# A change to a kernel

A Trainium2 kernel in raw Bass. Each change is traced through the code before it is run; then its result is given, and at the end why.

## The inputs

From the reference program:

~~~python
D_MODEL = 1024
BATCH = 1
SEQ = 512
DEPTH = 4
CTX_LEN = 256
GRID_W = 64
N_MIXERS = 3
EPS = 1e-6
GDN_HEAD_DIM = 128
GDN_QK_HEADS = D_MODEL // GDN_HEAD_DIM
GDN_V_HEADS = 2 * GDN_QK_HEADS
GDN_KEY_DIM = GDN_QK_HEADS * GDN_HEAD_DIM
GDN_VAL_DIM = GDN_V_HEADS * GDN_HEAD_DIM
GDN_CONV_DIM = 2 * GDN_KEY_DIM + GDN_VAL_DIM
GDN_IN_DIM = GDN_CONV_DIM + GDN_VAL_DIM + 4 * GDN_V_HEADS
GDN_CONV_WIDTH = 4
GDN_CHUNK = 64
LRU_WIDTH = D_MODEL
LRU_BLOCKS = 8
LRU_BLOCK = LRU_WIDTH // LRU_BLOCKS
LRU_CONV_WIDTH = 4
LRU_C = 8.0
ATT_HEAD_DIM = 64
ATT_Q_HEADS = D_MODEL // ATT_HEAD_DIM
ATT_KV_HEADS = ATT_Q_HEADS // 4
ATT_GROUP = ATT_Q_HEADS // ATT_KV_HEADS
ATT_Q_DIM = ATT_Q_HEADS * ATT_HEAD_DIM
ATT_KV_DIM = ATT_KV_HEADS * ATT_HEAD_DIM
ATT_IN_DIM = 2 * ATT_Q_DIM + 2 * ATT_KV_DIM
ATT_WINDOW = 128
ATT_BLOCK = 128
ROPE_BASE = 10000.0
N_GDN_LAYERS = (DEPTH + 2) // 3
N_LRU_LAYERS = (DEPTH + 1) // 3
N_ATT_LAYERS = DEPTH // 3
~~~

The reference program's inputs, by name, type and shape:

~~~text
x: float32 [1, 512, 1024]
c: float32 [1, 1024]
ctx: float32 [1, 256, 1024]
c_ctx: float32 [1024]
ada_w: float32 [4, 1024, 3072]
ada_b: float32 [4, 3072]
norm_pre: float32 [4, 1024]
norm_post: float32 [4, 1024]
gdn_w_in: float32 [2, 1024, 6208]
gdn_conv_w: float32 [2, 4, 4096]
gdn_a_log: float32 [2, 2, 16]
gdn_dt_bias: float32 [2, 2, 16]
gdn_g_norm: float32 [2, 128]
gdn_w_out: float32 [2, 2048, 1024]
lru_w_in: float32 [1, 1024, 2048]
lru_conv_w: float32 [1, 4, 1024]
lru_conv_b: float32 [1, 1024]
lru_w_ra: float32 [1, 2, 8, 128, 128]
lru_b_ra: float32 [1, 2, 1024]
lru_w_ri: float32 [1, 2, 8, 128, 128]
lru_b_ri: float32 [1, 2, 1024]
lru_lam: float32 [1, 2, 1024]
lru_w_out: float32 [1, 1024, 1024]
att_w_in: float32 [1, 1024, 2560]
att_sinks: float32 [1, 16]
att_w_out: float32 [1, 1024, 1024]
~~~

## The kernel

This version passes the check below. Parts that the changes do not touch are left out, as marked.

~~~python
from contextlib import ExitStack
import numpy as np
import concourse.bass as bass
from concourse import mybir
F32 = mybir.dt.float32
U32 = mybir.dt.uint32
BF16 = mybir.dt.bfloat16
ACT = mybir.ActivationFunctionType
ALU = mybir.AluOpType
AX = mybir.AxisListType
ds = bass.ds
D = 1024
P = 128
KD = D // P
SEQ, CTX = 512, 256
T = CTX + SEQ
NT = T // P
CT = CTX // P
DEPTH = 4
EPS = 1e-6
# ... lines 21 to 27 left out
LNEXP = "natural_log_exp_and_others"
BIG = 1e30
LAYERS_RUN = DEPTH
def shape_constants():
    r = np.arange(P)
    ident = np.eye(P)
    ones = np.ones((P, P))
# ... lines 35 to 52 left out
    for lv in range(LEVELS):
        blk = r >> lv
        for par in range(2):
            cols = blk[blk % 2 == par]
# ... lines 57 to 60 left out
class Sig:
    def __init__(self, env, name, per=1, step=1, loops=1):
        if name not in env.counted:
            sem = env.ctx.enter_context(env.nc.semaphore(name))
            env.counted[name] = [sem, per * step]
            env.raised.append((sem, per * step))
        entry = env.counted[name]
        self.sem, self.base = entry
        self.per, self.step, self.n = per, step, 0
        entry[1] += loops * per * step
    def at(self, h, k=None):
        k = self.per if k is None else k
        return h * (self.per * self.step) + (self.base + k * self.step)
    def next(self, h):
        self.n = self.n % self.per + 1
        return self.at(h, self.n)
def hold(env, eng):
    eng.sem_inc(env.held, 1)
# ... lines 79 to 83 left out
def build(nc, a):
    ctx = ExitStack()
    with ctx:
        env = Env()
        env.raised = []
        env.nc, env.ctx, env.a, env.counted = nc, ctx, a, {}
        sb = lambda n, s, d=F32: ctx.enter_context(nc.sbuf_tensor(n, s, d))
        env.cst = sb("cst", [P, CST_W])
        env.mask = sb("mask", [P, MASK_W], U32)
        env.vec = sb("vec", [P, 5, P])
        env.mod = sb("mod", [P, DEPTH, 24, 2])
        env.amul = sb("amul", [P, DEPTH, KD, 2])
        env.gmul = sb("gmul", [P, DEPTH, KD, 2])
        env.stat = sb("stat", [P, 8, 16])
        env.epsc = sb("epsc", [P, 4])
        env.identb = sb("identb", [P, P], BF16)
        env.x = sb("x", [P, NT, D])
        env.hT = sb("hT", [P, KD, T])
        env.W = sb("W", [P, 6, KD, P])
        arena_bytes = (nc.sbuf_bytes_remaining() if callable(nc.sbuf_bytes_remaining) else nc.sbuf_bytes_remaining) - 256
        arena_bytes = arena_bytes // 64 * 64
        env.arena_w = arena_bytes // 4
        env.arena = sb("arena", [P, env.arena_w])
        env.ps = ctx.enter_context(nc.psum_tensor("ps", [P, 8, 512], F32))
        env.ident, env.ones, env.upper, env.lower, env.cap_f, env.cap_b, env.perm = (
            env.cst[:, i * P:(i + 1) * P] for i in range(7))
        env.cos, env.sin = (env.cst[:, 7 * P + i * SEQ:7 * P + (i + 1) * SEQ] for i in range(2))
        env.band = env.cst[:, 7 * P + 2 * SEQ:]
        env.m4 = env.mask[:].rearrange("p (two l c) -> p two l c", two=2, l=LEVELS)
        env.held = ctx.enter_context(nc.semaphore("held"))
# ... lines 114 to 121 stand in the diff
            elif l % 3 == 1:
                phases.append(lru_phase(env, l))
# ... lines 124 to 130 stand in the diff
                    eng.sem_inc(sem, first)
            for n, ph in enumerate(phases):
                if kind in ph:
                    ph[kind](eng)
                if n + 1 < len(phases):
# ... lines 136 to 173 left out
def start_phase(env):
    a = env.a
    v = carve(env, ADA_ARENA)
    env.ada_wsem = [Sig(env, f"ada_w{i}", 1, 16, DEPTH) for i in range(ADA_CHUNKS)]
# ... lines 178 to 184 left out
    turned = Sig(env, "vec_turned", 1)
    dve_s = Sig(env, "start_dve", 4)
    act_s = Sig(env, "start_act", 2)
    def sync(sp):
        sp.dma_start(env.cst[:], a["cst"]).then_inc(loaded.sem, 16)
        sp.dma_start(env.mask[:], a["mask"]).then_inc(loaded.sem, 16)
        sp.dma_start(env.x[:, 0:CT, :], a["ctx"].rearrange("o (t p) d -> p (o t) d", p=P)).then_inc(loaded.sem, 16)
        sp.dma_start(env.x[:, CT:NT, :], a["x"].rearrange("o (t p) d -> p (o t) d", p=P)).then_inc(loaded.sem, 16)
        sp.wait_ge(cleared.sem, cleared.at(0))
        for name, blk, row, n in loads:
            src = flat_dram(a[name]).rearrange("(r q) -> r q", q=P)
            for i in range(0, n, P):
                m = min(P, n - i)
                sp.dma_start(v.rows[row:row + m, blk + i // P, :], src[i:i + m, :]).then_inc(loaded.sem, 16)
        for c in range(ADA_CHUNKS):
            ada_load(env, sp, v, env.ada_wsem, slice(0, 1), c)
    def vector(dve):
        dve.memset(v.rows, 0.0).then_inc(cleared.sem, 1)
        dve.wait_ge(turned.sem, turned.at(0))
        dve.tensor_copy(env.vec[:, 0:4, :], env.ps[:, 0, :].rearrange("p (a b) -> p a b", a=4)).then_inc(dve_s.sem, 1)
        dve.wait_ge(dve_s.sem, dve_s.next(0))
        dve.tensor_copy(env.vec[:, 4, :], env.ps[:, 1, 0:P]).then_inc(dve_s.sem, 1)
        dve.wait_ge(dve_s.sem, dve_s.next(0))
        dve.tensor_copy(env.identb[:], env.ident).then_inc(dve_s.sem, 1)
        dve.wait_ge(dve_s.sem, dve_s.next(0))
        dve.memset(env.epsc[:, 0:1], EPS).then_inc(dve_s.sem, 1)
        dve.wait_ge(dve_s.sem, dve_s.next(0))
        dve.memset(env.epsc[:, 1:2], EPS * P)
        dve.memset(env.epsc[:, 2:3], 0.0)
        dve.memset(env.epsc[:, 3:4], 1.0)
# ... lines 215 to 219 left out
    def scalar(act):
        act.wait_ge(dve_s.sem, dve_s.at(0))
        c = env.vec[:, 0, 0:16]
        act.activation(c, c, ACT.Silu).then_inc(act_s.sem, 1)
        act.wait_ge(act_s.sem, act_s.next(0))
        act.copy(env.stat[:, 0, 0:16], c).then_inc(act_s.sem, 1)
    return dict(sync=sync, vector=vector, tensor=tensor, scalar=scalar)
# ... lines 227 to 247 left out
    def sync(sp):
        with sp.Fori(0, DEPTH - 1) as h:
            for c in range(NCH):
                sp.wait_ge(used.sem, used.at(h, c + 1))
                hold(env, sp)
                ada_load(env, sp, v, wsem, ds(h + 1, 1), c)
# ... lines 254 to 273 left out
    def scalar(act):
        with act.Fori(0, DEPTH) as h:
            for c in range(NCH):
                act.wait_ge(used.sem, used.at(h, c + 1))
                act.wait_ge(summed.sem, summed.at(h, c + 1 - 2))
                act.copy(v.part[:, c % 2], env.ps[:, c % 2, :]).then_inc(kept.sem, 1)
                act.wait_ge(kept.sem, kept.next(h))
# ... lines 281 to 288 left out
        bias = env.vec[:, 1, ADAB_ROW:ADAB_ROW + 96].rearrange("p (l n) -> p l n", l=DEPTH)
# ... lines 290 to 305 left out
    return dict(sync=sync, tensor=tensor, scalar=scalar, vector=vector)
def norm_phase(env, l):
# ... lines 308 to 313 left out
    ssq, var, std, rstd = (env.stat[:, i, 0:NT] for i in range(4))
    def scalar(act):
        for t in range(NT):
            act.activation(v.junk[:, t % 2], env.x[:, t], ACT.Square, accum_out=env.stat[:, 0, t:t + 1]).then_inc(sq.sem, 1)
            act.wait_ge(sq.sem, sq.next(0))
        act.wait_ge(dv.sem, dv.at(0, 1))
        act.activation(std, var, ACT.Sqrt).then_inc(sq.sem, 1)
        act.wait_ge(sq.sem, sq.next(0))
        for k in range(KD):
            act.wait_ge(tr.sem, tr.at(0, 2 * k + 2))
            act.activation(env.hT[:, k, CTX:T], env.ps[:, 2 * (k % 2) + 1, :], ACT.Identity,
                           bias=env.mod[:, l, k, 0:1], scale=env.amul[:, l, k, 0:1]).then_inc(ev_l.sem, 1)
            act.wait_ge(ev_l.sem, ev_l.next(0))
    def vector(dve):
        dve.wait_ge(sq.sem, sq.at(0, NT))
        dve.tensor_scalar(var, ssq, 1.0 / D, EPS, ALU.mult, ALU.add).then_inc(dv.sem, 1)
        dve.wait_ge(dv.sem, dv.next(0))
        dve.wait_ge(sq.sem, sq.at(0, NT + 1))
        dve.reciprocal(rstd, std).then_inc(dv.sem, 1)
        dve.wait_ge(dv.sem, dv.next(0))
        for t in range(NT):
            dve.tensor_scalar(v.xn[:, t], env.x[:, t], env.stat[:, 3, t:t + 1], None, ALU.mult).then_inc(dv.sem, 1)
            dve.wait_ge(dv.sem, dv.next(0))
        for k in range(KD):
            dve.wait_ge(tr.sem, tr.at(0, 2 * k + 1))
            dve.tensor_scalar(env.hT[:, k, 0:CTX], env.ps[:, 2 * (k % 2), 0:CTX], env.amul[:, l, k, 1:2],
                              env.mod[:, l, k, 1:2], ALU.mult, ALU.add).then_inc(ev_c.sem, 1)
            dve.wait_ge(ev_c.sem, ev_c.next(0))
# ... lines 342 to 351 left out
    return dict(scalar=scalar, vector=vector, tensor=tensor)
# ... lines 353 to 360 left out
        mm = pe.matmul(env.ps[:, b, 0:t1 - t0], env.ones, src[:, t0:t1], start=True, stop=True)
# ... lines 362 to 372 left out
class Seq:
    def __init__(self, env, name, keys, step=1, inner=None):
        if name not in env.counted:
            sem = env.ctx.enter_context(env.nc.semaphore(name))
            env.counted[name] = [sem, step]
            env.raised.append((sem, step))
        entry = env.counted[name]
        self.name, self.keys = name, list(keys)
        self.sem, self.base, self.step, self.n = entry[0], entry[1], step, 0
        self.place = {key: i for i, key in enumerate(self.keys)}
        self.units = {key[0] for key in self.keys} if inner is None else set(inner)
        entry[1] += step * len(self.keys)
    def at(self, *key):
        if key not in self.place:
            assert key[0] not in self.units, (self.name, key)
            return self.base
        return self.base + self.step * (self.place[key] + 1)
    def up(self, *key):
        assert self.keys[self.n] == key, (self.name, self.keys[self.n], key)
        self.n += 1
        return self.sem, self.step
GU = 2 * GH
# ... lines 395 to 406 stand in the diff
            cost = COST[use[0]] if use[0] in COST else COST[use[1]] if use[0] in "XVZ" else ((1,), (2,))[int(use[1])]
            hi = len(cost) if hi is None else hi
            if lo == 0:
                before[n, use] = (b, last_in.get(b))
                last_in[b] = (n, use)
            first = CT if use == "G0" and short else lo
# ... lines 413 to 425 stand in the diff
                add(use, bank)
                bank = 13 - bank
        spent, goal, at = 0.0, 0.0, 0
# ... lines 429 to 435 stand in the diff
            plan[n, p] = here
            done[n, p] = [use for use, i, k in here if i == k - 1]
            uses += [(n, use) for use in done[n, p]]
        assert at == len(steps)
    return plan, done, uses, before
def gdn_phase(env, l, j):
    a = env.a
    last = l == DEPTH - 1
    LO = CTX if last else 0
    w_in = a["gdn_w_in"][j]
    NEG, KDEC, DCH = range(3)
# ... lines 447 to 453 left out
    QKD = [[v.QKD[2 * u + d] for d in range(2)] for u in range(2)]
    qdw = env.W[:, 3:6].rearrange("p a b c -> p (a b c)").rearrange("p (i c n) -> p i c n", i=4, c=NT)
    QD = [[qdw[:, 2 * u + d] for d in range(2)] for u in range(2)]
    plan, done, uses, before = fill_plan(last)
    U = range(GU)
    SLOTS = range(-2, GU + 1)
    TILES = range(-2, 2 * GH - 2)
    BOTH = range(2)
    seq = lambda name, keys, step=1: Seq(env, "gdn_" + name, keys, step)
    t_w = seq("t_w", [("w",)], 16)
    t_ld = seq("t_ld", [(k,) for k in ("dt0", "dt1", "al0", "al1")], 16)
    t_set = seq("t_set", [(k,) for k in ("sgn", "neg", "zero", "wpad", "r1", "r0f", "r0b", "pad", "xb0", "xb1", "el", "er", "erm0", "erm1", "off", "nid",
                                         "capf", "capb", "hot0", "hot1")])
    t_pad = seq("t_pad", [("w",)])
    t_mm = seq("t_mm", [(k,) for k in ("rows", "turn", "total")])
    t_dve = seq("t_dve", [(k,) for k in ("z0", "z1", "abs", "pos", "sp", "g", "gcf", "gcb", "lnb", "hi", "r1", "mid", "r2", "low", "tok0", "tok1",
                                         "kd0", "kd1", "kt0", "kt1", "neg")])
    t_act = seq("t_act", [(k,) for k in ("al", "e1", "l1", "eg", "neg0", "neg1", "kdec", "dch0", "dch1")])
# ... lines 472 to 476 left out
    eg = seq("eg", [(m, d) for m in U for d in BOTH], 16)
    st = seq("st", [(m,) for m in U], 16)
    ad = Seq(env, "gdn_fill_done", uses, inner=range(GU - 2))
    aev = Seq(env, "gdn_fill_kept", uses, inner=range(GU - 2))
# ... lines 481 to 501 left out
    xrs = seq("x_rs", [(n,) for n in TILES])
# ... lines 503 to 515 left out
    ZC, KC_, QC, VC = 4096, 1024, 0, 2048
# ... lines 517 to 527 left out
    def unit(d, c):
# ... lines 529 to 533 left out
    def cols(c):
        return slice(c * P, (c + 1) * P)
    def padcols(c):
        o = PAD_AT[0] + c * P if c < CT else PAD_AT[1] + (c - CT) * P
        return slice(o, o + P)
    tab = v.table.rearrange("p (k c d) n -> p k c d n", k=3, c=NT)
    R0, R1, R2, R3, R4, R5 = (flat(t) for t in (MF[0], MF[1], MT[0], MT[1], NAT[0], NAT[1]))
    tokT = QKD[0][0]
    parts = [flat(QKD[1][i // 2])[:, 384 * (i % 2):384 * (i % 2) + 384].bitcast(BF16) for i in range(3)]
# ... lines 543 to 548 stand in the diff
        wk = w_in.rearrange("(k p) n -> p k n", p=P)
# ... lines 550 to 573 left out
        sp.wait_ge(t_act.sem, t_act.at("eg"))
# ... lines 575 to 582 left out
        for n in SLOTS:
            m = n + 1
            if 0 <= m < GU:
                sp.wait_ge(ro.sem, ro.at(m - 2, NT - 1, 1))
                sp.wait_ge(qdd.sem, qdd.at(m - 1, 1))
                for d in BOTH:
                    sp.dma_start(flat(QD[m % 2][d]), a["rows"][d, m].partition_broadcast(P)).then_inc(*eg.up(m, d))
            if 0 <= m and m + 1 < GU:
                sp.wait_ge(ad.sem, ad.at(n, "E3"))
                load_el(m + 1)
            if n + 1 in TILES:
                sp.wait_ge(ad.sem, ad.at(n, "X1"))
                load_x(n + 1)
            if n - 1 in U:
# ... lines 597 to 624 stand in the diff
            if starts and prev:
                pe.wait_ge(aev.sem, aev.at(*prev))
            if use[0] == "E":
                d, half = part // 2, part % 2
# ... lines 629 to 728 left out
        def scan(m, p):
            s = p // 3 if p != 1 else 0
            for d in BOTH:
# ... lines 732 to 745 left out
                else:
                    pe.wait_ge(rve.sem, rve.at(m, s, d, "v" if out_at(s) else "k"))
                    if s < NT - 1:
                        if s == 0:
                            pe.wait_ge(aev.sem, aev.at(m // 2 * 2 - 1, "k1"))
# ... lines 751 to 758 left out
                    pe.matmul(ps[:, 4 + d, 3 * P:4 * P], v.V[:, d], QKD[m % 2][d][:, c], start=(s == 0),
# ... lines 760 to 765 stand in the diff
                    scan(n, p)
                for use, i, steps in plan[n, p]:
                    fill(n, use, i, steps)
    def scalar(act):
        ps = env.ps
        hold(env, act)
        act.preload_act_table_set(LNEXP)
        act.wait_ge(t_ld.sem, t_ld.at("al1"))
        act.activation(alc, alc, ACT.Exp).then_inc(*t_act.up("al"))
        act.wait_ge(t_dve.sem, t_dve.at("abs"))
# ... lines 776 to 794 stand in the diff
            three = ps[:, b, 0:384].rearrange("p (c n) -> p c n", n=P)
            padded = slice(PAD_AT[part % 2], PAD_AT[part % 2] + t1 - t0)
            act.wait_ge(ad.sem, ad.at(n, use))
            if use[0] == "E":
                d, half = part // 2, part % 2
                act.wait_ge(ro.sem, ro.at(m - 2, NT - 1, d))
                act.activation(QKD[m % 2][d][:, 3 * half:3 * half + 3], three, ACT.Exp).then_inc(*aev.up(n, use))
            elif use[0] == "X":
                act.wait_ge(convx.sem, convx.at(n - 1, 3))
                act.copy(v.pad[:, 0, padded], src).then_inc(*aev.up(n, use))
            elif use[0] == "V":
                act.wait_ge(convv.sem, convv.at(m - 1, 3))
                act.wait_ge(ad.sem, ad.at(n - 1, "t1"))
# ... lines 808 to 850 left out
        def values(m, s):
            for d in BOTH:
                c = chunk(d, s)
                act.wait_ge(rv.sem, rv.at(m, s, d))
                if s < NT - 1:
                    act.activation(v.VK[:, d], ps[:, 4 + d, P:2 * P], ACT.Copy,
                                   scale=sc_col(KDEC, c, m, d)).then_inc(*rve.up(m, s, d, "k"))
                if out_at(s):
                    act.copy(v.V[:, d], ps[:, 4 + d, P:2 * P]).then_inc(*rve.up(m, s, d, "v"))
        def silu_x(n):
            h = (n + 2) // 2
            act.wait_ge(convx.sem, convx.at(n, 3))
            act.wait_ge(ad.sem, ad.at(n - 1, "G1"))
            if n % 2 == 0:
                act.wait_ge(ad.sem, ad.at(n - 1, "k1"))
# ... lines 866 to 868 left out
            for i, (t0, t1) in enumerate(PARTS):
# ... lines 870 to 873 left out
        def silu_v(m):
            act.wait_ge(convv.sem, convv.at(m, 3))
            for i, (t0, t1) in enumerate(PARTS):
                act.activation(v.pad[:, 1, PAD_AT[i]:PAD_AT[i] + t1 - t0], v.acc[:, 1, t0 + 2 * i:t1 + 2 * i],
# ... lines 878 to 886 stand in the diff
                    values(n, p // 3)
                if p == 9 and n in TILES:
                    silu_x(n)
                if p == 11:
                    hold(env, act)
                    act.preload_act_table_set(LNEXP)
# ... lines 893 to 896 left out
    def vector(dve):
        ps = env.ps
        dve.memset(sgn, 1.0).then_inc(*t_set.up("sgn"))
# ... lines 900 to 924 left out
        dve.tensor_copy(hot[:, 1], env.ident[:, 0:1].broadcast_to([P, P])).then_inc(*t_set.up("hot1"))
# ... lines 926 to 935 left out
        dve.tensor_tensor(R0, R0, R1, ALU.add).then_inc(*t_dve.up("sp"))
        dve.wait_ge(t_dve.sem, t_dve.at("sp"))
# ... lines 938 to 943 left out
        dve.tensor_copy(R2[64:P], R0[64:P]).then_inc(*t_dve.up("lnb"))
        dve.wait_ge(t_dve.sem, t_dve.at("lnb"))
# ... lines 946 to 954 left out
        dve.wait_ge(t_mm.sem, t_mm.at("turn"))
        dve.tensor_copy(tokT[:, 0:4], ps[:, 2, :].rearrange("p (c n) -> p c n", n=P)).then_inc(*t_dve.up("tok0"))
        dve.tensor_copy(tokT[:, 4:6], ps[:, 3, 0:2 * P].rearrange("p (c n) -> p c n", n=P)).then_inc(*t_dve.up("tok1"))
        dve.wait_ge(t_dve.sem, t_dve.at("tok1"))
# ... lines 959 to 961 left out
        dve.wait_ge(t_mm.sem, t_mm.at("total"))
# ... lines 963 to 966 left out
        dve.wait_ge(t_act.sem, t_act.at("dch1"))
        dve.tensor_scalar(tab[:, NEG], tab[:, NEG], -1.0, None, ALU.mult).then_inc(*t_dve.up("neg"))
        dve.wait_ge(t_dve.sem, t_dve.at("neg"))
# ... lines 970 to 979 left out
        def levels(m, p):
# ... lines 981 to 983 left out
                    dve.wait_ge(aev.sem, aev.at(m - 1, ("E1", "E3")[d]))
                    dve.tensor_tensor(NAT[d], v.KK, QKD[m % 2][d], ALU.mult).then_inc(*natd.up(m, d))
            elif p < 15:
                lv = (p - 2) // 2
                s = 1 << lv
                for d in BOTH:
                    wide = lambda t: t.rearrange("p (b s) -> p b s", s=s).unsqueeze(1).broadcast_to([P, NT, 64 // s, s])
                    bank = lambda b: ps[:, b, 0:384].rearrange("p (c b s) -> p c b s", c=NT, s=s)
# ... lines 992 to 1016 left out
                    dve.wait_ge(aev.sem, aev.at(m - 1 if m % 2 == 0 else m - 2, "G1"))
                    c = LO // P
                    dve.tensor_tensor(QKD[m % 2][d][:, c:NT], QKD[m % 2][d][:, c:NT], v.QK[:, c:NT], ALU.mult).then_inc(*qkd.up(m, d))
        def scan(m, p):
            s = p // 3
            for d in BOTH:
# ... lines 1023 to 1027 left out
                else:
# ... lines 1029 to 1037 left out
                    if s == LO // P and d == 0:
                        dve.wait_ge(st.sem, st.at(m - 2))
# ... lines 1040 to 1043 left out
        def finish(m):
            ot = v.OT[:, m % 2, LO:T]
            dve.wait_ge(ors.sem, ors.at(m))
# ... lines 1047 to 1053 stand in the diff
            for p in range(POS):
                if p == 0 and n % 2 and m in U:
                    dve.wait_ge(aev.sem, aev.at(n - 1, "G1"))
# ... lines 1057 to 1061 left out
                if p == 7 and n in TILES:
                    h = (n + 2) // 2
                    dve.wait_ge(aev.sem, aev.at(n, "X1"))
                    dve.wait_ge(sx.sem, sx.at(n - 1, 1))
                    conv(0, h + (8 if n % 2 == 0 else 0), convx, n, q_from(n))
# ... lines 1067 to 1073 stand in the diff
                    t = v.k if n % 2 == 0 else v.q
                    dve.wait_ge(xrs.sem, xrs.at(n))
                    lo = q_from(n)
                    dve.tensor_tensor(t[:, lo:T], t[:, lo:T], v.sq[:, lo:T], ALU.mult).then_inc(*nrm.up(n))
    def gpsimd(pool):
        pool.wait_ge(t_set.sem, t_set.at("hot1"))
        pool.wait_ge(t_dve.sem, t_dve.at("neg"))
        idb = env.ident.unsqueeze(1).broadcast_to([P, NT, P])
# ... lines 1082 to 1115 left out
    return dict(sync=sync, tensor=tensor, scalar=scalar, vector=vector, gpsimd=gpsimd)
def lru_phase(env, l):
# ... lines 1118 to 1122 left out
    seq = lambda name, keys, step=1: Seq(env, "lru_" + name, keys, step)
    per = lambda *inner: [(n,) + k for n in N for k in inner]
# ... lines 1125 to 1130 left out
    st = seq("st", per(*one), 16)
# ... lines 1132 to 1150 left out
    def sync(sp):
        w_in = a["lru_w_in"][j].rearrange("(k p) n -> p k n", p=P)
        gw = (a["lru_w_ra"][j], a["lru_w_ri"][j])
        def load_u(n):
            sp.dma_start(env.W[:, n % 2], w_in[:, :, U0 + n * P:U0 + (n + 1) * P]).then_inc(*wu.up(n))
        def load_z(n):
            sp.dma_start(env.W[:, 2 + n % 2], w_in[:, :, n * P:(n + 1) * P]).then_inc(*wz.up(n))
        def load_g(n):
            for g in range(4):
                sp.dma_start(v.gw[n % 2][:, g], gw[g % 2][g // 2, n]).then_inc(*wg.up(n, g))
        load_u(0)
        load_z(0)
        load_g(0)
        for n in N:
            if n + 1 < LRU_N:
                sp.wait_ge(ud.sem, ud.at(n))
                load_u(n + 1)
                sp.wait_ge(zd.sem, zd.at(n))
                load_z(n + 1)
                sp.wait_ge(gd.sem, gd.at(n, 3))
                load_g(n + 1)
            if n >= 1:
                sp.wait_ge(og.sem, og.at(n - 1, 1))
                sp.wait_ge(st.sem, st.at(n - 2))
                sp.dma_start(a["scratch"][n - 1], v.gt[(n - 1) % 2]).then_inc(*st.up(n - 1))
        sp.wait_ge(og.sem, og.at(LRU_N - 1, 1))
        sp.wait_ge(st.sem, st.at(LRU_N - 2))
        sp.dma_start(a["scratch"][LRU_N - 1], v.gt[(LRU_N - 1) % 2]).then_inc(*st.up(LRU_N - 1))
        sp.wait_ge(st.sem, st.at(LRU_N - 1))
    def tensor(pe):
        ps = env.ps
# ... lines 1182 to 1204 left out
        ps = env.ps
# ... lines 1206 to 1313 left out
    def gpsimd(pool):
        for n in N:
            for d in range(2):
                pool.wait_ge(sig.sem, sig.at(n, 2 * d + 1, 1))
                for i, (t0, t1) in enumerate(PARTS):
                    x = v.i[n % 2][:, d, t0:t1]
                    pool.tensor_tensor(x, x, u_part(n, i), ALU.mult).then_inc(*iu.up(n, d, i))
    return dict(sync=sync, tensor=tensor, scalar=scalar, vector=vector, gpsimd=gpsimd)
# ... lines 1322 to 1328 left out
        steps = [(use, i, c) for use in ATT_USES for i, c in enumerate(ATT_COST.get(use, ATT_COST.get(use[-1])))]
        last = {use: max(i for u, i, c in steps if u == use) for use in ATT_USES}
        each = sum(c for _, _, c in steps) / ATT_STEP
        spent, goal, at = 0.0, 0.0, 0
# ... lines 1333 to 1345 left out
def att_phase(env, l):
# ... lines 1347 to 1354 left out
    seq = lambda name, keys, step=1: Seq(env, "att_" + name, keys, step)
# ... lines 1356 to 1360 left out
    before = {}
    for g in G:
        for i, use in enumerate(ATT_USES):
# ... lines 1364 to 1377 left out
    st = seq("st", [(g,) for g in G], 16)
    ad = seq("fill_done", [(g, use) for g in G for use in ATT_USES])
    aev = seq("fill_act", [(g, use) for g in G for use in ATT_USES if use not in on_dve])
# ... lines 1381 to 1396 left out
    QC, KC, VC, ZC = 0, 1024, 1280, 1536
# ... lines 1398 to 1444 left out
        ps = env.ps
# ... lines 1446 to 1529 left out
    def scalar(act):
        ps = env.ps
# ... lines 1532 to 1549 left out
        def exps(p):
# ... lines 1551 to 1553 left out
            for i in range(2):
# ... lines 1555 to 1559 left out
                act.activation(v.s[n % 2][:, r, 0:w], pair_cols(w, i), ACT.Exp, bias=v.nm[:, n % 2, r:r + 1],
                               accum_out=v.sums[:, n % 2, r:r + 1]).then_inc(*ex.up(p, i))
# ... lines 1562 to 1580 left out
        ps = env.ps
# ... lines 1582 to 1643 left out
    def gpsimd(pool):
        for g in G:
            k = v.k[g % 2][:, CTX:T]
            pool.wait_ge(dev.sem, dev.at(g, "kp"))
            pool.tensor_tensor(k, k, v.rot, ALU.add).then_inc(*rad.up(g, "k"))
            for u in range(2):
                q = v.q[g % 2][:, u, CTX:T]
                pool.wait_ge(ad.sem, ad.at(g, f"qp{u}"))
                pool.tensor_tensor(q, q, env.cos, ALU.mult).then_inc(*cosd.up(g, u))
                pool.wait_ge(dev.sem, dev.at(g, f"qp{u}"))
# ... lines 1654 to 1659 stand in the diff
    KC = 16 if name == "gdn" else 8
# ... lines 1661 to 1762 stand in the diff
def kernel(**inputs):
# ... lines 1764 to 1768 left out
    for name in _INS:
        arrays[f"in_{name}"] = np.ascontiguousarray(inputs[name])
        aps[name] = nc.dram_tensor(f"in_{name}", arrays[f"in_{name}"].shape, F32, kind="ExternalInput").ap()
    for name, arr, dt in (("cst", cst, F32), ("mask", mask, U32)):
        arrays[f"in_{name}"] = arr
        aps[name] = nc.dram_tensor(f"in_{name}", arr.shape, dt, kind="ExternalInput").ap()
    aps["rows"] = nc.dram_tensor("decay_rows", (2, 16, T), F32).ap()
    aps["split"] = nc.dram_tensor("decay_split", (2, 16, 6, T), BF16).ap()
    aps["scratch"] = nc.dram_tensor("gated", (16, P, T), F32).ap()
    aps["out"] = nc.dram_tensor("out_0", (1, SEQ, D), F32, kind="ExternalOutput").ap()
    build(nc, aps)
    return _run(nc, [arrays], core_ids=[0]).results[0]["out_0"]
~~~

## The check

Each version is built for the chip and then run in the instruction-level simulator with its race detector on. The run must end, and the outputs must be finite and agree with the reference within bounds. A version can fail by a data race, a semaphore race, a deadlock, NaN or inf, wrong values, a read of memory that it has not written, or a refusal by the build. The simulator fills memory that was never written with NaN and refuses most reads of bytes that still belong to an earlier tile.

## Change 1, to the kernel above

~~~diff
--- before.py
+++ after.py
@@ -114,8 +114,8 @@
         env.bar = ctx.enter_context(nc.semaphore("phase_done"))
         phases = [start_phase(env), ada_phase(env)]
         gdn_i = 0
+        phases.append(norm_phase(env, 0))
         for l in range(LAYERS_RUN):
-            phases.append(norm_phase(env, l))
             if l % 3 == 0:
                 phases.append(gdn_phase(env, l, gdn_i))
                 gdn_i += 1
@@ -124,7 +124,6 @@
             else:
                 phases.append(att_phase(env, l))
             phases.append(out_phase(env, l))
-        phases.append(store_phase(env))
         def run(kind, eng):
             if kind == "gpsimd":
                 for sem, first in env.raised:
@@ -395,12 +394,14 @@
 POS = 20
 FILL = (8, 7, 3, 6, 4, 4, 5, 6, 2, 6, 4, 4, 5, 6, 2, 2, 6, 4, 2, 99)
 AFTER = {"x": 12, "G": 16, "k": 16, "t": 16}
+FIRST = {"X0": 0, "X1": 1, "V0": 2, "V1": 4, "Z0": 6, "Z1": 8, "x0": 12, "x1": 12, "G0": 16, "G1": 16}
 SPLIT = {2: (0, 6, 8), 4: (0, 3, 5, 7, 8), 6: (0, 2, 4, 5, 6, 7, 8)}
 COST = {"E": (0.5, 0.15, 0.15, 0.15), "0": (1,) * 8, "1": (2,) * 8, "G": (0.52,) * 3, "t": (0.26,) * 3, "k": (0.26,) * 3}
 def fill_plan(last):
     plan, done, uses, before, last_in = {}, {}, [], {}, {}
     for n in range(-2, GU + 1):
         unit, tile = 0 <= n + 1 < GU, n < 2 * GH - 2
+        fresh = unit and n >= 0
         short = last and n % 2 == 1
         steps, bank = [], 6
         def add(use, b, lo=0, hi=None):
@@ -413,13 +414,15 @@
             steps.extend((use, i, len(cost), cost[i]) for i in range(first, hi))
         order = [f"E{i}" for i in range(4)] * unit + (["X1"] if short else ["X0", "X1"]) * tile
         order += (["o1"] if last else ["o0", "o1"]) * (0 <= n - 1 < GU)
-        order += ["V0", "V1"] * unit + (["x1"] if short else ["x0", "x1"]) * tile + ["Z0"] * (unit and not last)
+        order += ["V0", "V1"] * fresh + (["x1"] if short else ["x0", "x1"]) * tile + ["Z0"] * (fresh and not last)
+        if n == -2:
+            order = ["X0", "X1", "V0", "V1"] + ["Z0"] * (not last) + ["Z1", "x0", "x1"]
         for use in order:
             add(use, bank)
             bank = 13 - bank
         small = ["G0", "G1"] * tile + ["k0", "k1"] * (tile and n % 2) + ["t0", "t1"] * unit
         for i, use in enumerate(small):
-            if unit:
+            if fresh:
                 add("Z1", bank, *SPLIT[len(small)][i:i + 2])
                 add(use, 13 - bank)
             else:
@@ -429,7 +432,8 @@
         for p in range(POS):
             goal += FILL[p]
             here = []
-            while at < len(steps) and spent < goal and p >= AFTER.get(steps[at][0][0], 0):
+            least = (lambda use: FIRST[use]) if n == -2 else (lambda use: AFTER.get(use[0], 0))
+            while at < len(steps) and (spent < goal or n == -2) and p >= least(steps[at][0]):
                 here.append(steps[at][:3])
                 spent += steps[at][3]
                 at += 1
@@ -543,6 +547,8 @@
     hot = QKD[0][1]
     sgn, dtc, alc = (env.stat[:, 6, i:i + 1] for i in range(3))
     wraw, wpad = env.W[:, 3, :, 0:64], env.W[:, 4]
+    def vz(n):
+        return -2 if n == -1 else n
     def q_from(n):
         return CTX if last and n % 2 else 0
     def sync(sp):
@@ -597,28 +603,32 @@
                 sp.wait_ge(og.sem, og.at(n - 1, 1))
                 sp.dma_start(a["scratch"][n - 1][:, LO:T], v.OT[:, (n - 1) % 2, LO:T]).then_inc(*st.up(n - 1))
             if 0 <= m and m + 1 < GU:
-                sp.wait_ge(ad.sem, ad.at(n, "V1"))
+                sp.wait_ge(ad.sem, ad.at(vz(n), "V1"))
                 load_v(m + 1)
-                sp.wait_ge(ad.sem, ad.at(n, "Z1"))
+                sp.wait_ge(ad.sem, ad.at(vz(n), "Z1"))
                 load_z(m + 1)
         sp.wait_ge(st.sem, st.at(GU - 1))
     def tensor(pe):
         ps = env.ps
         pe.wait_ge(t_pad.sem, t_pad.at("w"))
         project(pe, env, 4, (0, 1)).then_inc(*t_mm.up("rows"))
-        pe.wait_ge(t_dve.sem, t_dve.at("lnb"))
-        for c in range(NT):
-            mm = pe.transpose(ps[:, 2 + c // 4, cols(c % 4)], R2[:, cols(c)], env.ident)
-        mm.then_inc(*t_mm.up("turn"))
-        pe.wait_ge(t_dve.sem, t_dve.at("tok1"))
-        pe.wait_ge(t_set.sem, t_set.at("hot1"))
-        for d in BOTH:
-            mm = pe.matmul(ps[:, 4 + d, 0:NT * 16], hot[:, d], tokT[:, :, 32 * d:32 * d + 16], start=True, stop=True)
-        mm.then_inc(*t_mm.up("total"))
-        pe.wait_ge(t_act.sem, t_act.at("dch1"))
-        pe.wait_ge(t_dve.sem, t_dve.at("neg"))
+        def table(p):
+            if p == 3:
+                pe.wait_ge(t_dve.sem, t_dve.at("lnb"))
+                for c in range(NT):
+                    mm = pe.transpose(ps[:, 2 + c // 4, cols(c % 4)], R2[:, cols(c)], env.ident)
+                mm.then_inc(*t_mm.up("turn"))
+            if p == 5:
+                pe.wait_ge(t_dve.sem, t_dve.at("tok1"))
+                pe.wait_ge(t_set.sem, t_set.at("hot1"))
+                for d in BOTH:
+                    mm = pe.matmul(ps[:, 4 + d, 0:NT * 16], hot[:, d], tokT[:, :, 32 * d:32 * d + 16], start=True, stop=True)
+                mm.then_inc(*t_mm.up("total"))
+            if p == POS - 1:
+                pe.wait_ge(t_act.sem, t_act.at("dch1"))
+                pe.wait_ge(t_dve.sem, t_dve.at("neg"))
         def fill(n, use, i, steps):
-            m, part = n + 1, int(use[1])
+            m, part = max(n + 1, 0), int(use[1])
             b, prev = before[n, use]
             t0, t1 = PARTS[part % 2]
             starts = i == 0 or (use == "G0" and q_from(n) and i == CT)
@@ -760,6 +770,8 @@
                               stop=True).then_inc(*ro.up(m, s, d))
         for n in SLOTS:
             for p in range(POS):
+                if n == -2:
+                    table(p)
                 if n + 1 in U and p >= 2:
                     levels(n + 1, p)
                 if n in U and 1 <= p <= 17:
@@ -776,19 +788,23 @@
         act.activation(R1, R1, ACT.Exp, scale=-1.0).then_inc(*t_act.up("e1"))
         act.wait_ge(t_act.sem, t_act.at("e1"))
         act.activation(R1, R1, ACT.Ln, bias=env.epsc[:, 3:4]).then_inc(*t_act.up("l1"))
-        act.wait_ge(t_dve.sem, t_dve.at("gcb"))
-        act.activation(R5[0:64], R2[0:64], ACT.Exp).then_inc(*t_act.up("eg"))
-        act.wait_ge(t_dve.sem, t_dve.at("tok1"))
-        for d in BOTH:
-            act.activation(tab[:, NEG, :, d], tokT[:, :, 32 * d:32 * d + 16], ACT.Exp).then_inc(*t_act.up(f"neg{d}"))
-        act.wait_ge(t_dve.sem, t_dve.at("kt1"))
-        act.activation(tab[:, KDEC], tab[:, KDEC], ACT.Exp).then_inc(*t_act.up("kdec"))
-        for d in BOTH:
-            act.activation(tab[:, DCH, :, d], ps[:, 4 + d, 0:NT * 16].rearrange("p (c n) -> p c n", n=16),
-                           ACT.Exp).then_inc(*t_act.up(f"dch{d}"))
-        act.wait_ge(t_act.sem, t_act.at("dch1"))
+        def table(p):
+            if p == 2:
+                act.wait_ge(t_dve.sem, t_dve.at("gcb"))
+                act.activation(R5[0:64], R2[0:64], ACT.Exp).then_inc(*t_act.up("eg"))
+            if p == 4:
+                act.wait_ge(t_dve.sem, t_dve.at("tok1"))
+                for d in BOTH:
+                    act.activation(tab[:, NEG, :, d], tokT[:, :, 32 * d:32 * d + 16], ACT.Exp).then_inc(*t_act.up(f"neg{d}"))
+            if p == 6:
+                act.wait_ge(t_dve.sem, t_dve.at("kt1"))
+                act.activation(tab[:, KDEC], tab[:, KDEC], ACT.Exp).then_inc(*t_act.up("kdec"))
+                for d in BOTH:
+                    act.activation(tab[:, DCH, :, d], ps[:, 4 + d, 0:NT * 16].rearrange("p (c n) -> p c n", n=16),
+                                   ACT.Exp).then_inc(*t_act.up(f"dch{d}"))
+                act.wait_ge(t_act.sem, t_act.at("dch1"))
         def keep(n, use):
-            m, part = n + 1, int(use[1])
+            m, part = max(n + 1, 0), int(use[1])
             b = before[n, use][0]
             t0, t1 = PARTS[part % 2]
             src = ps[:, b, 0:t1 - t0]
@@ -878,9 +894,12 @@
                                ACT.Silu).then_inc(*sv.up(m, i))
         for n in SLOTS:
             m = n + 1
-            hold(env, act)
-            act.preload_act_table_set(LNEXP)
+            if n > -2:
+                hold(env, act)
+                act.preload_act_table_set(LNEXP)
             for p in range(POS):
+                if n == -2:
+                    table(p)
                 if m in U and p >= 1:
                     levels(m, p)
                 if n in U and p % 3 == 1 and p <= 16:
@@ -1047,7 +1066,7 @@
             dve.scalar_tensor_tensor(ot, ot, env.vec[:, 1, GN_ROW + j:GN_ROW + j + 1], v.sq[:, LO:T],
                                      ALU.mult, ALU.mult).then_inc(*og.up(m, 0))
             dve.wait_ge(og.sem, og.at(m, 0))
-            dve.wait_ge(aev.sem, aev.at(m - 1, "Z1"))
+            dve.wait_ge(aev.sem, aev.at(vz(m - 1), "Z1"))
             dve.tensor_tensor(ot, ot, v.sz[:, m % 2, LO:T], ALU.mult).then_inc(*og.up(m, 1))
         for n in SLOTS:
             m = n + 1
@@ -1067,7 +1086,7 @@
                 if p == 9 and n - 1 in U:
                     finish(n - 1)
                 if p == 13 and m in U:
-                    dve.wait_ge(aev.sem, aev.at(n, "V1"))
+                    dve.wait_ge(aev.sem, aev.at(vz(n), "V1"))
                     dve.wait_ge(sv.sem, sv.at(m - 1, 1))
                     conv(1, 16 + m, convv, m, 0)
                 if p == 15 and n in TILES:
@@ -1654,6 +1673,9 @@
                 pool.wait_ge(cosd.sem, cosd.at(g, u))
                 pool.tensor_tensor(q, q, v.rot, ALU.add).then_inc(*rad.up(g, u))
     return dict(sync=sync, tensor=tensor, scalar=scalar, vector=vector, gpsimd=gpsimd)
+OUT_AHEAD = 2
+OUT_TURN = {(2, 3): 0, (3, 1): 1, (3, 3): 2, (4, 2): 3, (5, 2): 4}
+OUT_ORDER = ("Y0", "Y1", "X0", "X1", "E0", "Y2", "E1", "X2", "E2", "Y3", "X3", "E3", "Y4", "X4", "E4", "Y5", "X5", "E5")
 def out_phase(env, l):
     a = env.a
     name = ("gdn", "lru", "att", "gdn")[l]
@@ -1661,102 +1683,163 @@
     w_out = a[name + "_w_out"][l // 3].rearrange("(k p) n -> p k n", p=P)
     last = l == DEPTH - 1
     tiles = list(range(CT, NT)) + ([] if last else list(range(CT)))
+    TN = range(len(tiles))
+    order = [(s[0], int(s[1])) for s in OUT_ORDER if int(s[1]) < len(tiles) and not (last and s[0] != "Y")]
+    turn = {} if last else OUT_TURN
     v = carve(env, [("g", (KC, T)), ("w", (KC, D))])
     wf = env.W[:].rearrange("p a b c -> p (a b c)")
     gb = wf[:, 0:2 * D].rearrange("p (s n) -> p s n", s=2)
-    dg = wf[:, 2 * D:2 * D + 2 * 512].rearrange("p (i n) -> p i n", i=2)
-    yt = wf[:, 4 * D:6 * D].rearrange("p (i n) -> p i n", i=2)
-    NGRP = KC // 4
-    ld = [Sig(env, f"out_ld{i}", 8, 16) for i in range(NGRP)]
-    dgd = Sig(env, "out_dgd", 16)
-    gbm = Sig(env, "out_gbm", 4)
-    gbe = Sig(env, "out_gbe", 4)
-    mmd = Sig(env, "out_mm", len(tiles))
-    sqd = Sig(env, f"out_sq{len(tiles)}", 3 * len(tiles))
-    std = Sig(env, f"out_st{len(tiles)}", 5 * len(tiles))
-    xad = Sig(env, f"out_xa{len(tiles)}", len(tiles))
+    dg = wf[:, 2 * D:3 * D].rearrange("p (i n) -> p i n", i=2)
+    yt, junk, xn = (wf[:, i * D:(i + 1) * D] for i in (3, 4, 5))
+    seq = lambda name, keys, step=1: Seq(env, "out_" + name, keys, step)
+    per = lambda m: [(n, i) for n in TN for i in range(m)]
+    ld = [seq(f"ld{k}", [("g",), ("w",)], 16) for k in range(KC)]
+    dgd = seq("diag", [(n, i) for n in range(4) for i in range(4)])
+    gbm = seq("gain_mm", [(n,) for n in range(4)])
+    gbe = seq("gain", [(n,) for n in range(4)])
+    mmd = seq("mm", per(2))
+    ysq = seq("y_square", per(2))
+    yvar = seq("y_var", per(2))
+    ystd = seq("y_std", per(1))
+    yrs = seq("y_rstd", per(1))
+    ym = seq("y_scaled", per(2))
+    xad = seq("x_added", per(1))
+    xsq = seq("x_square", per(1))
+    xvar = seq("x_var", per(1))
+    xstd = seq("x_std", per(1))
+    xrs = seq("x_rstd", per(1))
+    xnd = seq("x_norm", per(1))
+    trd = seq("turned", per(1))
+    hta = seq("h_act", per(4))
+    htd = seq("h_dve", per(4))
+    stored = seq("stored", per(1), 16)
     def sync(sp):
+        g0 = CTX if last else 0
         for k in range(KC):
-            g0 = CTX if last else 0
-            sp.dma_start(v.g[:, k, g0:T], a["scratch"][k][:, g0:T]).then_inc(ld[k // 4].sem, 16)
-            sp.dma_start(v.w[:, k], w_out[:, k]).then_inc(ld[k // 4].sem, 16)
-    def bank(t):
-        return 2 * ((t - CT) if t >= CT else t)
+            sp.dma_start(v.g[:, k, g0:T], a["scratch"][k][:, g0:T]).then_inc(*ld[k].up("g"))
+            sp.dma_start(v.w[:, k], w_out[:, k]).then_inc(*ld[k].up("w"))
+        if last:
+            for n, t in enumerate(tiles):
+                sp.wait_ge(xad.sem, xad.at(n, 0))
+                sp.dma_start(a["out"][0, (t - CT) * P:(t - CT + 1) * P], env.x[:, t]).then_inc(*stored.up(n, 0))
+            sp.wait_ge(stored.sem, stored.at(len(tiles) - 1, 0))
+    def bank(n):
+        return 2 * (n % 4)
+    def side(n):
+        return 0 if tiles[n] >= CT else 1
     def tensor(pe):
         ps = env.ps
+        def product(n, i, k):
+            t = tiles[n]
+            return pe.matmul(ps[:, bank(n) + i, :], v.g[:, k, t * P:(t + 1) * P], v.w[:, k, i * 512:(i + 1) * 512],
+                             start=(k == 0), stop=(k == KC - 1))
+        def gain(n):
+            pe.wait_ge(dgd.sem, dgd.at(n, 3))
+            pe.matmul(ps[:, 4 + n, :], env.ones, dg[:, n % 2], start=True, stop=True).then_inc(*gbm.up(n))
+        def turned(n):
+            pe.wait_ge(xnd.sem, xnd.at(n, 0))
+            for k in range(KD):
+                mm = pe.transpose(ps[:, bank(n) + k // 4, (k % 4) * P:(k % 4 + 1) * P], xn[:, k * P:(k + 1) * P], env.ident)
+            mm.then_inc(*trd.up(n, 0))
+        for k in range(KC):
+            pe.wait_ge(ld[k].sem, ld[k].at("w"))
+            for n in range(OUT_AHEAD):
+                for i in range(2):
+                    mm = product(n, i, k)
+                    if k == KC - 1:
+                        mm.then_inc(*mmd.up(n, i))
+            if k < 4:
+                gain(k)
+        for n in TN[OUT_AHEAD:]:
+            if n < 4:
+                pe.wait_ge(gbe.sem, gbe.at(bank(n) - 4 + 1))
+            else:
+                pe.wait_ge(hta.sem, hta.at(n - 4, 3))
+                pe.wait_ge(htd.sem, htd.at(n - 4, 3))
+            for q in range(4):
+                i = q // 2
+                for k in range(q % 2 * KC // 2, (q % 2 + 1) * KC // 2):
+                    mm = product(n, i, k)
+                if q % 2:
+                    mm.then_inc(*mmd.up(n, i))
+                if (n, q) in turn:
+                    turned(turn[n, q])
+        if not last:
+            turned(len(tiles) - 1)
+    def scalar(act):
+        ps = env.ps
         for n in range(4):
-            pe.wait_ge(dgd.sem, dgd.at(0, 4 * n + 4))
-            pe.matmul(ps[:, n, :], env.ones, dg[:, n % 2], start=True, stop=True).then_inc(gbm.sem, 1)
-        pe.wait_ge(gbe.sem, gbe.at(0))
-        for k in range(KC):
-            if k % 4 == 0:
-                pe.wait_ge(ld[k // 4].sem, ld[k // 4].at(0))
-            for t in range(CT, NT):
+            act.wait_ge(gbm.sem, gbm.at(n))
+            act.copy(gb[:, n // 2, (n % 2) * 512:(n % 2 + 1) * 512], ps[:, 4 + n, :]).then_inc(*gbe.up(n))
+        drawn = [ysq.base, xsq.base]
+        for stage, n in order:
+            t, s = tiles[n], side(n)
+            if stage == "Y":
+                act.wait_ge(xsq.sem, drawn[1])
                 for i in range(2):
-                    mm = pe.matmul(ps[:, bank(t) + i, :], v.g[:, k, t * P:(t + 1) * P], v.w[:, k, i * 512:(i + 1) * 512],
-                                   start=(k == 0), stop=(k == KC - 1))
-                if k == KC - 1:
-                    mm.then_inc(mmd.sem, 1)
-        if not last:
-            for t in range(CT):
-                pe.wait_ge(std.sem, std.at(0, 5 * (t + 1)))
-                for i in range(2):
-                    for k in range(KC):
-                        mm = pe.matmul(ps[:, bank(t) + i, :], v.g[:, k, t * P:(t + 1) * P], v.w[:, k, i * 512:(i + 1) * 512],
-                                       start=(k == 0), stop=(k == KC - 1))
-                mm.then_inc(mmd.sem, 1)
-    def scalar(act):
+                    act.wait_ge(mmd.sem, mmd.at(n, i))
+                    act.wait_ge(ysq.sem, ysq.at(n - 1, i))
+                    act.activation(junk[:, i * 512:(i + 1) * 512], ps[:, bank(n) + i, :], ACT.Square,
+                                   accum_out=env.stat[:, 4, 2 * n + i:2 * n + i + 1]).then_inc(*ysq.up(n, i))
+                drawn[0] = ysq.at(n, 1)
+                act.wait_ge(yvar.sem, yvar.at(n, 1))
+                act.activation(env.stat[:, 6, n:n + 1], env.stat[:, 5, n:n + 1], ACT.Sqrt).then_inc(*ystd.up(n, 0))
+            elif stage == "X":
+                act.wait_ge(xad.sem, xad.at(n, 0))
+                act.wait_ge(ysq.sem, drawn[0])
+                act.wait_ge(xsq.sem, xsq.at(n - 1, 0))
+                act.activation(junk, env.x[:, t], ACT.Square, accum_out=env.stat[:, 0, n:n + 1]).then_inc(*xsq.up(n, 0))
+                drawn[1] = xsq.at(n, 0)
+                act.wait_ge(xvar.sem, xvar.at(n, 0))
+                act.activation(env.stat[:, 2, n:n + 1], env.stat[:, 1, n:n + 1], ACT.Sqrt).then_inc(*xstd.up(n, 0))
+            else:
+                act.wait_ge(trd.sem, trd.at(n, 0))
+                for k in range(4, KD):
+                    act.activation(env.hT[:, k, t * P:(t + 1) * P], ps[:, bank(n) + 1, (k - 4) * P:(k - 3) * P], ACT.Identity,
+                                   bias=env.mod[:, l + 1, k, s:s + 1],
+                                   scale=env.amul[:, l + 1, k, s:s + 1]).then_inc(*hta.up(n, k - 4))
+    def vector(dve):
+        ps = env.ps
         for n in range(4):
-            act.wait_ge(gbm.sem, gbm.at(0, n + 1))
-            act.copy(gb[:, n // 2, (n % 2) * 512:(n % 2 + 1) * 512], env.ps[:, n, :]).then_inc(gbe.sem, 1)
-            act.wait_ge(gbe.sem, gbe.next(0))
-        for n, t in enumerate(tiles):
-            act.wait_ge(mmd.sem, mmd.at(0, n + 1))
-            act.wait_ge(xad.sem, xad.at(0, n - 1))
-            for i in range(2):
-                act.activation(yt[:, n % 2, i * 512:(i + 1) * 512], env.ps[:, bank(t) + i, :], ACT.Square,
-                               accum_out=env.stat[:, 4, 2 * n + i:2 * n + i + 1]).then_inc(sqd.sem, 1)
-                act.wait_ge(sqd.sem, sqd.next(0))
-            act.wait_ge(std.sem, std.at(0, 5 * n + 2))
-            act.activation(env.stat[:, 6, n:n + 1], env.stat[:, 5, n:n + 1], ACT.Sqrt).then_inc(sqd.sem, 1)
-            act.wait_ge(sqd.sem, sqd.next(0))
-    def vector(dve):
-        for n in range(4):
-            s = n // 2
-            dve.wait_ge(gbm.sem, gbm.at(0, n - 1))
+            dve.wait_ge(gbm.sem, gbm.at(n - 2))
             for i in range(4):
                 k = (n % 2) * 4 + i
-                dve.tensor_scalar(dg[:, n % 2, i * P:(i + 1) * P], env.ident, env.gmul[:, l, k, s:s + 1], None,
-                                  ALU.mult).then_inc(dgd.sem, 1)
-                dve.wait_ge(dgd.sem, dgd.next(0))
-        dve.wait_ge(gbe.sem, gbe.at(0))
-        for n, t in enumerate(tiles):
+                dve.tensor_scalar(dg[:, n % 2, i * P:(i + 1) * P], env.ident, env.gmul[:, l, k, n // 2:n // 2 + 1], None,
+                                  ALU.mult).then_inc(*dgd.up(n, i))
+        dve.wait_ge(gbe.sem, gbe.at(3))
+        for stage, n in order:
+            t, s = tiles[n], side(n)
             st = lambda r: env.stat[:, r, n:n + 1]
-            dve.wait_ge(sqd.sem, sqd.at(0, 3 * n + 2))
-            dve.tensor_tensor(st(5), env.stat[:, 4, 2 * n:2 * n + 1], env.stat[:, 4, 2 * n + 1:2 * n + 2], ALU.add).then_inc(std.sem, 1)
-            dve.wait_ge(std.sem, std.next(0))
-            dve.tensor_scalar(st(5), st(5), 1.0 / D, EPS, ALU.mult, ALU.add).then_inc(std.sem, 1)
-            dve.wait_ge(std.sem, std.next(0))
-            dve.wait_ge(sqd.sem, sqd.at(0, 3 * n + 3))
-            dve.reciprocal(st(7), st(6)).then_inc(std.sem, 1)
-            dve.wait_ge(std.sem, std.next(0))
-            for i in range(2):
-                c = slice(i * 512, (i + 1) * 512)
-                dve.scalar_tensor_tensor(yt[:, n % 2, c], env.ps[:, bank(t) + i, :], st(7),
-                                         gb[:, 0 if t >= CT else 1, c], ALU.mult, ALU.mult).then_inc(std.sem, 1)
-                dve.wait_ge(std.sem, std.next(0))
-    def gpsimd(pool):
-        for n, t in enumerate(tiles):
-            pool.wait_ge(std.sem, std.at(0, 5 * n + 5))
-            pool.tensor_tensor(env.x[:, t], env.x[:, t], yt[:, n % 2], ALU.add).then_inc(xad.sem, 1)
-            pool.wait_ge(xad.sem, xad.next(0))
-    return dict(sync=sync, tensor=tensor, scalar=scalar, vector=vector, gpsimd=gpsimd)
-def store_phase(env):
-    out_s = Sig(env, "stored", 1, 16)
-    def sync(sp):
-        sp.dma_start(env.a["out"].rearrange("o (t p) d -> p (o t) d", p=P), env.x[:, CT:NT, :]).then_inc(out_s.sem, 16)
-        sp.wait_ge(out_s.sem, out_s.at(0))
-    return dict(sync=sync)
+            if stage == "Y":
+                dve.wait_ge(ysq.sem, ysq.at(n, 1))
+                dve.tensor_tensor(st(5), env.stat[:, 4, 2 * n:2 * n + 1], env.stat[:, 4, 2 * n + 1:2 * n + 2],
+                                  ALU.add).then_inc(*yvar.up(n, 0))
+                dve.wait_ge(yvar.sem, yvar.at(n, 0))
+                dve.tensor_scalar(st(5), st(5), 1.0 / D, EPS, ALU.mult, ALU.add).then_inc(*yvar.up(n, 1))
+                dve.wait_ge(ystd.sem, ystd.at(n, 0))
+                dve.reciprocal(st(7), st(6)).then_inc(*yrs.up(n, 0))
+                dve.wait_ge(yrs.sem, yrs.at(n, 0))
+                dve.wait_ge(xad.sem, xad.at(n - 1, 0))
+                for i in range(2):
+                    c = slice(i * 512, (i + 1) * 512)
+                    dve.scalar_tensor_tensor(yt[:, c], ps[:, bank(n) + i, :], st(7), gb[:, s, c],
+                                             ALU.mult, ALU.mult).then_inc(*ym.up(n, i))
+                dve.wait_ge(ym.sem, ym.at(n, 1))
+                dve.tensor_tensor(env.x[:, t], env.x[:, t], yt, ALU.add).then_inc(*xad.up(n, 0))
+            elif stage == "X":
+                dve.wait_ge(xsq.sem, xsq.at(n, 0))
+                dve.tensor_scalar(st(1), st(0), 1.0 / D, EPS, ALU.mult, ALU.add).then_inc(*xvar.up(n, 0))
+                dve.wait_ge(xstd.sem, xstd.at(n, 0))
+                dve.reciprocal(st(3), st(2)).then_inc(*xrs.up(n, 0))
+                dve.wait_ge(xrs.sem, xrs.at(n, 0))
+                dve.wait_ge(trd.sem, trd.at(n - 1, 0))
+                dve.tensor_scalar(xn, env.x[:, t], st(3), None, ALU.mult).then_inc(*xnd.up(n, 0))
+            else:
+                dve.wait_ge(trd.sem, trd.at(n, 0))
+                for k in range(4):
+                    dve.tensor_scalar(env.hT[:, k, t * P:(t + 1) * P], ps[:, bank(n), k * P:(k + 1) * P], env.amul[:, l + 1, k, s:s + 1],
+                                      env.mod[:, l + 1, k, s:s + 1], ALU.mult, ALU.add).then_inc(*htd.up(n, k))
+    return dict(sync=sync, tensor=tensor, scalar=scalar, vector=vector)
 _INS = ["x", "c", "ctx", "c_ctx", "ada_w", "ada_b", "norm_pre", "norm_post", "gdn_w_in", "gdn_conv_w", "gdn_a_log",
         "gdn_dt_bias", "gdn_g_norm", "gdn_w_out", "lru_w_in", "lru_conv_w", "lru_conv_b", "lru_w_ra", "lru_b_ra",
         "lru_w_ri", "lru_b_ri", "lru_lam", "lru_w_out", "att_w_in", "att_sinks", "att_w_out"]
~~~

### Trace

1. The hunks, in order.
   - build: norm_phase only for l=0; store_phase dropped.
   - fill_plan: slot n=-2 also carries V0, V1, Z0, Z1 for unit 0 and starts fills by FIRST; slot -1 loses V and Z.
   - vz(n) maps -1 to -2; sync, finish and conv waits use it.
   - tensor and scalar: setup work moves into table(p) during slot -2 (banks 2 to 5); fill and keep use m = max(n+1, 0).
   - scalar: no LNEXP preload at the top of slot -2.
   - out_phase: rewritten with Seq semaphores, banks 2*(n%4), W slices gb/dg/yt/junk/xn, the next layer's norm into hT, and the output DMA on the new semaphore out_stored.

2. fill_plan at n=-2. `unit` is false (n+1=-1) and `tile` true. The order is X0, X1, V0, V1, (Z0), Z1, x0, x1, then G0, G1. FIRST gives 0, 1, 2, 4, 6, 8, 12, 12, 16, 16: never decreasing, all below POS=20, and every use has a key. The `spent` limit is lifted for this slot, so `assert at == len(steps)` holds. At n=-1, `fresh` is false, so small uses take the else branch and Z1 is not added twice.

3. Do any waits still name (-1,"V1") or (-1,"Z1")? Seq.at returns base for a missing key outside `units`, which would pass too early. The printed sites read `ad.at(vz(n), "V1")`, `ad.at(vz(n), "Z1")`, `aev.at(vz(m - 1), "Z1")` and `aev.at(vz(n), "V1")`. For m=0, vz(-1) is -2, where the keys exist. In keep, V at n=-2 takes m=0 and waits convv.at(-1,3) and ad.at(-3,"t1"), both base, for a first use.

4. Can the interleaved table lock up slot -2? PE runs X0 at p0, X1 at p1, V0 at p2 (its bank needs aev X0), the transposes at p3 after lnb, V1 at p4, and the totals at p5 after tok1. ACT keeps X0 and X1 at p0 and p1, does eg at p2 after gcb, and waits tok1 at p4. DVE reaches tok1 after PE's "turn" at p3, and PE's route to p3 needs ACT only through X0. At p6 ACT waits kt1; PE has by then passed p5, needing no later ACT work. No cycle appears in the printed lines. Fills alternate banks 6 and 7, away from the table's 2 to 5. Aliasing of R0 to R5 with carve's buffers rests on left-out lines.

5. out_phase banks. Tiles n=0,1 use banks 0 to 3 and gains use banks 4 to 7. n=2 waits gbe.at(4-4+1=1), so banks 4 and 5 have been copied; n=3 waits gbe.at(3). n=4 returns to banks 0 and 1 after hta(0,3) and htd(0,3). turned(0) writes banks 0 and 1 after xnd(0). DVE issues that after waiting ym(0,1), itself behind ysq(0,1), so both readers are finished. In E, ACT reads bank+1 and DVE reads bank, so they do not share a bank, and the Trainium skill's PSUM page makes collisions a matter of bank and quadrant. This closes.

6. Does the order of turned() lock? turned(0) follows (2,3); DVE's X1 waits trd(0). turned(1) at (3,1) needs X1, which needs mmd(1) and trd(0). turned(2) at (3,3) needs X2, after Y2 and E1, which need mmd(2) and trd(1). n=4 needs E0. turned(3) at (4,2) needs X3 after Y3; turned(4) at (5,2) needs X4 after Y4; turned(5) is last. Each precedes its need.

7. SBUF in out_phase. W has 6*8*128=6144 columns: gb 0 to 2047, dg 2048 to 3071, yt 3072 to 4095, junk 4096 to 5119, xn 5120 to 6143. yt is rewritten after xad(n-1), xn after trd(n-1), and junk under `drawn` and ysq.at(n-1,i). DVE's read of env.x in stage X follows xsq(n), which ACT issued after xad(n). All ordered.

8. ld[k] takes two DMAs of 16 and PE waits at("w") = base+32, the full total, so the Trainium skill's rule that only the full count means landed data is met. For KC=8, only ld0 to ld7 advance, in both constructor and increments.

9. Do all Seq counters advance as often as they are raised? The constructor does `entry[1] += step * len(self.keys)` whether or not anything calls up(). For layers 0 to 2, each with 6 tiles, dgd raises 16, gbm and gbe 4, mmd 12, ysq 12, yvar 12, hta and htd 24, xsq to trd 6: all equal to their key counts. Now `stored = seq("stored", per(1), 16)`: it is built in every out_phase, but its only `up` stands under `if last:`.

10. Numbers for out_stored. The first construction sets the entry to 16 and gpsimd raises the semaphore by 16. Layers 0, 1 and 2 each add 6*16=96 to the entry with no DMA: 16+288=304. At layer 3, base=304 and `stored.at(3, 0)` = 304+4*16 = 368. The semaphore actually gets 16+4*16 = 80.

11. Could anything else raise it? It is named "out_stored", used only in out_phase, and its printed increments are those four DMAs. The printed part of `run` raises each `env.raised` entry once by `first`. Lines 136 to 173 are left out; cumulative bases across layers leave no printed place for a reset or top-up. So `sp.wait_ge(stored.sem, stored.at(len(tiles) - 1, 0))` waits for 368 with 80 reached, for ever.

12. Other places in the last layer: order holds only Y0 to Y3, `turn` is empty and turned() is skipped, so xsq and the rest stay unraised. drawn[1] is xsq.base, which equals the count after three full layers, so Y is not blocked. The four output DMAs follow xad(n) and are issued before the bad wait. The semaphores of out_phase grow by roughly 20; the kernel's total cannot be formed from the printed lines.

13. Weighing: the gdn rearrangement and the out_phase pipeline close on printed lines, with unseen aliasing as the remaining doubt. The stored count is certain on every schedule: SP stalls at the end of layer 3 and the run never ends. The forecast is a hang.

Verdict before the run: it deadlocks (chance of passing: 4 in 100).

### Result

The version deadlocked.

~~~text
DeadlockException: Deadlock detected!
simulate(): machine quiescent with 5 timeline(s) still parked — deadlock:
  The program has branches, so an instruction said to be still to come may never run.
  Core 0: SP is stuck at I-38295 (UnconditionalBranch, just after kernel.py:1724): out_stored (Sem208) is 80 and must be >= 368. Everything found on this core that adds to it has run; SP I-1055 (DMACopy, kernel.py:1724) is the last in program order.
  Core 0: PE is stuck at I-38303 (EventSemaphore, just after kernel.py:1734): barrier_Pool_Activation_PE_DVE_SP_release (Sem97) is 0 and must be >= 1. PL I-38310 (EventSemaphore) would add 4, but comes 1 instruction after I-38309, where PL is stuck.
  Core 0: PL is stuck at I-38309 (EventSemaphore): barrier_Pool_Activation_PE_DVE_SP_gather (Sem96) is 3 and must be >= 4. SP I-38306 (Drain, just after kernel.py:1724) would add 1, but comes 1 instruction after I-38295, where SP is stuck.
  Core 0: DVE is stuck at I-38305 (EventSemaphore, just after kernel.py:1828): barrier_Pool_Activation_PE_DVE_SP_release (Sem97) is 0 and must be >= 1. PL I-38310 (EventSemaphore) would add 4, but comes 1 instruction after I-38309, where PL is stuck.
  Core 0: ACT is stuck at I-38301 (EventSemaphore, just after kernel.py:1786): barrier_Pool_Activation_PE_DVE_SP_release (Sem97) is 0 and must be >= 1. PL I-38310 (EventSemaphore) would add 4, but comes 1 instruction after I-38309, where PL is stuck.
~~~

## Trying a fix

Steps 9 to 11 found this fault: the message has SP parked with out_stored at 80 and 368 required, as computed there. A repair can keep layers 0 to 2 from counting stores never issued. Giving `stored` its keys only when `last` keeps every DMA and the final wait.

~~~diff
--- before.py
+++ after.py
@@ -1713,5 +1713,5 @@
     hta = seq("h_act", per(4))
     htd = seq("h_dve", per(4))
-    stored = seq("stored", per(1), 16)
+    stored = seq("stored", per(1) if last else [], 16)
     def sync(sp):
         g0 = CTX if last else 0
~~~

Layers 0 to 2 now add nothing to the entry, so layer 3 has base 16 and waits for 16+64 = 80, the value the message shows reached. An empty key list is harmless in `Seq`, and `up` and `at` are called only under `last`. The other engines were parked only at the closing barrier. The remaining risk is a wrong output that the deadlock hid from the comparison; the printed tile order and row slices argue against it. Chance of passing: 90 in 100.

The patched version passed the check.

The run confirms the counter fault and the repair: the check, outputs included, passes; the patched version was not run on a chip. The patch cures it and gives up no overlap: the same DMAs and final wait remain. The lists from `xsq` to `htd` still count unraised keys in layer 3; that is harmless while no later phase reads them, and is worth mending alike. No run tested the change's other hunks alone.

## Why change 1 failed

The deciding rule is in `Seq`: `entry[1] += step * len(self.keys)` runs on construction, so a wait for a later count on that counter needs an increment for every key counted before it. Before the change, `store_phase` was built once, after all layers, and its one DMA matched its `Sig`. A chip would hang too, since no instruction supplies the missing increments; the Trainium skill's page on debugging hangs lists unsatisfiable semaphore waits as a cause.

The trace in hindsight. Steps 9 to 11 decided it and hold. Step 4's claim that PE's route to p3 needs ACT only through X0 is too narrow: PE waits for `lnb`, which DVE issues after `sp`, and `sp` adds the `R1` that ACT writes under `l1`. ACT issues `l1` before its first slot, so no cycle follows. Step 11 left lines 136 to 173 open; the message settles that, since everything found that adds to `out_stored` had run. Steps 3 and 4 rested partly on left-out lines (the keys of `convv`, the buffers behind R0 to R5). The patched version keeps that code unchanged and passes the check. Step 12 rightly held the unraised `xsq` group harmless in the last layer.

To carry over. When a phase that is built more than once uses a cumulative counter, check that every construction whose keys a later wait relies on also emits the same increments, especially where the increments stand under a condition such as the last layer.
